# A change to a kernel

A Trainium2 kernel in Tile. Each change is traced through the code before it is run; then its result is given, and at the end why.

## The inputs

From the reference program:

~~~python
D_MODEL = 1024
BATCH = 1
SEQ = 1024
DEPTH = 1
CHUNK = 64
PLE_DIM = 256
MIX_WIDTH = D_MODEL // 2
N_BRANCH = 3
A_HEAD_DIM = 64
A_HEADS = MIX_WIDTH // A_HEAD_DIM
A_LEFT_CHUNKS = 8
A_BAND = (A_LEFT_CHUNKS + 1) * CHUNK
REL_CLIP = 128
B_KERNEL = 31
C_HEAD_DIM = 128
C_HEADS = MIX_WIDTH // C_HEAD_DIM
C_CONV = 4
D_FF = 4 * D_MODEL
ALPHA = (2 * DEPTH) ** 0.25
BETA = (8 * DEPTH) ** -0.25
LN_EPS = 1e-5
RMS_EPS = 1e-6
NEG_INF = -1e30
IN_SIZES = ([MIX_WIDTH] * 3
            + [2 * MIX_WIDTH]
            + [MIX_WIDTH] * 4
            + [C_HEADS] * 2
            + [D_MODEL] * N_BRANCH)
IN_WIDTH = sum(IN_SIZES)
kernel_name = "hybrid_streaming_encoder_block"
_first_inputs = setup_inputs
_narrow_inputs = setup_inputs
~~~

## The kernel

This version passes the check below. Parts that the changes do not touch are left out, as marked.

~~~python
import math
from contextlib import ExitStack
import concourse.bass as bass
import concourse.tile as tile
from concourse import mybir
from concourse.masks import make_identity
from concourse._compat import with_exitstack
F32 = mybir.dt.float32
F32R = mybir.dt.float32r
AF = mybir.ActivationFunctionType
ALU = mybir.AluOpType
AX = mybir.AxisListType
P = 128
T = 1024
D = 1024
NT = T // P
NK = D // P
MIX = 512
NH = 8
HD = 64
CH = 4
# ... lines 22 to 29 left out
MAXF = 3e38
O_QA, O_KA, O_VA, O_UB = 0, 512, 1024, 1536
O_QC, O_KC, O_VC, O_ZC, O_BC = 2560, 3072, 3584, 4096, 4608
O_GATE = (4616, 5640, 6664)
def bc_last(ap, n):
    return bass.AP(tensor=ap.tensor, offset=ap.offset, ap=[list(a) for a in ap.ap] + [[0, n]])
def bc_mid(ap, n):
    a = [list(x) for x in ap.ap]
    return bass.AP(tensor=ap.tensor, offset=ap.offset, ap=[a[0], [0, n]] + a[1:])
def rows_bcast(ap, n):
    a = [list(x) for x in ap.ap]
    return bass.AP(tensor=ap.tensor, offset=ap.offset, ap=[[0, P], [1, n]])
@with_exitstack
def hybrid_block(ctx, tc, x, xT, pT, w_in, relb, conv_w, conv_b, cln_g, cln_b, dnw, a_log, dt_bias,
                 norm_g, w_branch, w_out, ln1_g, ln1_b, w_up, w_down, w_pg, w_pp, ln2_g, ln2_b, out,
                 stop=None, dbg=None):
    nc = tc.nc
    V, S, G, PE, SY = nc.vector, nc.scalar, nc.gpsimd, nc.tensor, nc.sync
# ... lines 48 to 54 stand in the diff
        if scoped[0] is not None:
            scoped[0].close()
        st = ExitStack()
        pool = st.enter_context(tc.tile_pool(name=name, bufs=1))
        scoped[0] = st
        def alloc(shape, dt, tag, bufs, name):
            return pool.tile(shape, dt, tag=tag, bufs=bufs, name=name)
# ... lines 62 to 76 stand in the diff
    V.memset(ones, 1.0)
    triU = cst.tile([P, P], F32, name="triU")
    G.affine_select(out=triU, in_=ones, pattern=[[1, P]], compare_op=ALU.is_ge, fill=0.0, base=0,
                    channel_multiplier=-1)
    nhalf = cst.tile([P, 64], F32, name="nhalf")
    V.memset(nhalf, -0.5)
    def cload(src, shape, name):
        t = cst.tile(shape, F32, name=name)
        SY.dma_start(t, src)
# ... lines 86 to 109 stand in the diff
        def __init__(self, ps_ap, n):
            self.ps, self.n, self.i = ps_ap, n, 0
# ... lines 112 to 133 stand in the diff
            xh, xl = acts[k0 + k]
            acc.mm(xh[:, tsl], wh[:, k, cs])
            acc.mm(xh[:, tsl], wl[:, k, cs])
            acc.mm(xl[:, tsl], wh[:, k, cs])
    def pow_mh(dst, src, n):
        G.tensor_tensor(dst, src, nhalf[:, :n], ALU.pow)
    xs = []
    for k in range(NK):
        raw = slot([P, T], name=f"xr{k}")
        SY.dma_start(raw, xT[k * P:(k + 1) * P, :])
        xh = slot([P, T], F32R, name=f"xh{k}")
        xl = slot([P, T], F32R, name=f"xl{k}")
        S.activation(xh, raw, AF.Copy)
        split_lo(V, xl, raw, xh)
        xs.append((xh, xl))
    adt = cst.tile([P, 8], F32, name="adt")
    SY.dma_start(adt[:, 0:4], rows_bcast(a_log, 4))
    SY.dma_start(adt[:, 4:8], rows_bcast(dt_bias, 4))
    dnw_s = cload(dnw, [P, 12, KC], "dnw_s")
    cw_s = cload(conv_w, [P, 4, KB], "cw_s")
# ... lines 154 to 164 stand in the diff
    def v_proj(g):
        vt = [slot([P, 2, 4, P], F32R, name=f"v{g}_{i}") for i in range(4)]
        cols = 264 if g == 0 else 256
        ws = []
        for k0 in (0, 4):
            src = wview(w_in, k0, 4, O_VA + 256 * g, 256)
            if g == 0:
                src = [src, wview(w_in, k0, 4, O_BC, 8)]
            ws.append(wload(src, 4, cols, f"wv{g}{k0}"))
        for t in range(NT):
            pv = bank("pj", name="pv")
            acc = Acc(pv[:, :cols], 24)
            for i, k0 in enumerate((0, 4)):
                mm_a(acc, xs, ws[i], 4, k0, slice(t * P, t * P + P))
            pvv = pv[:, :256].rearrange("p (h d) -> p h d", h=4)
            hi = vt[t // 2][:, t % 2, :, 0:HD]
            S.activation(hi, pvv, AF.Copy)
            split_lo(V, vt[t // 2][:, t % 2, :, HD:P], pvv, hi)
            if g == 0:
                V.tensor_copy(ba[:, t, :], pv[:, 256:264])
        return vt
    def qk_proj(p):
        qs = [slot([P, T], F32R, name=f"q{2*p+e}") for e in range(2)]
# ... lines 188 to 288 stand in the diff
            return cst.tile([P, CH, NT], F32, name=name)
        bl = ba[:, :, 0:4].rearrange("p c h -> p h c")
        al = ba[:, :, 4:8].rearrange("p c h -> p h c")
        beta, u, g, e, w1, gc, egc, edec, egl, nbe = [vt(n) for n in
                                                      ("beta", "dn_u", "dn_g", "dn_e", "dn_w", "gc", "egc",
                                                       "edec", "egl", "nbe")]
        S.activation(beta, bl, AF.Sigmoid)
        V.tensor_tensor(u, al, bc_last(adt[:, 4:8], NT), ALU.add)
        V.tensor_scalar(e, u, -1.0, None, ALU.mult)
        V.tensor_tensor(e, u, e, ALU.max)
        S.activation(e, e, AF.Exp, scale=-1.0)
# ... lines 300 to 311 left out
        pg = bank("m", name="pg")
# ... lines 313 to 318 left out
        S.activation(egl.rearrange("p h c -> p (h c)"), pg[:, 32:64], AF.Exp)
        S.activation(edec, edec, AF.Exp)
        S.activation(egc, gc, AF.Exp)
        V.tensor_tensor(nbe, beta, egc, ALU.mult)
        V.tensor_scalar(nbe, nbe, -1.0, None, ALU.mult)
        vec.update(beta=beta, gc=gc, egc=egc, edec=edec, egl=egl, nbe=nbe)
    def dn_proj(h):
# ... lines 326 to 335 stand in the diff
            for s_ in (1, 2, 3):
                V.scalar_tensor_tensor(acc[:, s_:], raw[:, :T - s_], cw[:, 3 - s_:4 - s_], acc[:, s_:],
                                       ALU.mult, ALU.add)
            S.activation(acc, acc, AF.Silu)
            res.append(acc)
# ... lines 341 to 347 stand in the diff
            for hf in range(2):
                sq = dn([P, 512], F32, "sd", 6, "sq")
                S.activation(sq[:, :512], qkv[i][:, 512 * hf:512 * hf + 512], AF.Square)
                for c4 in range(4):
                    col = i * 8 + hf * 4 + c4
                    PE.matmul(ssp[:, col:col + 1], lhsT=sq[:, c4 * P:(c4 + 1) * P], rhs=ones[:, 0:1],
                              start=True, stop=True)
        vecs = mp.tile([P, 4, NT], F32, tag="vecs", bufs=2, name="vecs")
# ... lines 356 to 372 left out
        blk_d = dr.tile([NT, 4, 32, 32], F32, name=f"blk{h}")
        inv_d = dr.tile([NT, 4, 32, 32], F32, name=f"inv{h}")
        LT = slot([P, T], name=f"LT{h}")
        aT = slot([P, T], name=f"aT{h}")
        for hf in range(2):
            sl = slice(512 * hf, 512 * hf + 512)
# ... lines 379 to 385 left out
            G.affine_select(out=ch3(DT), in_=ch3(DT), pattern=[[0, 4], [1, P]], compare_op=ALU.is_ge,
                            fill=0.0, base=0, channel_multiplier=-1)
            kk = bank("m", name="kk")
# ... lines 389 to 392 left out
            V.tensor_tensor(LT[:, sl], LT[:, sl], bcast(2, hf), ALU.mult)
            V.tensor_tensor(qT[:, sl], qT[:, sl], bcast(0, hf), ALU.mult)
            kq = bank("m", name="kq")
            for c4 in range(4):
                cs = slice((hf * 4 + c4) * P, (hf * 4 + c4 + 1) * P)
                PE.matmul(kq[:, c4 * P:(c4 + 1) * P], lhsT=kT[:, cs], rhs=qT[:, cs], start=True, stop=True)
            V.tensor_tensor(aT[:, sl], kq, DT, ALU.mult)
            S.activation(bg, bg, AF.Exp)
# ... lines 401 to 406 stand in the diff
        X = dn([P, T], F32, "X", 1, "X")
        tm = dn([P, 256], F32, "tm", 1, "tm")
        V.memset(X[:NB, :], 0.0)
        Xa = X[:NB, :]
        diag = bass.AP(tensor=Xa.tensor, offset=Xa.offset, ap=[list(Xa.ap[0]), [33, 32]])
        V.memset(diag, 1.0)
        X3 = X[:NB, :].rearrange("p (r c) -> p r c", c=32)
        for jj in range(31):
            nr, ncol = 31 - jj, jj + 1
            L = M[:NB, jj * 32 + jj + 1:jj * 32 + 32]
            R = X3[:, jj, 0:ncol]
            tv = tm[:NB, :nr * ncol].rearrange("p (r c) -> p r c", c=ncol)
            V.tensor_tensor(tv, bc_last(L, ncol), bc_mid(R, nr), ALU.mult)
# ... lines 420 to 426 stand in the diff
            for c4 in range(4):
                c = hf * 4 + c4
                PE.transpose(tp[:, c4 * P:(c4 + 1) * P], kT[:, c * P:(c + 1) * P], ident)
            V.tensor_tensor(ch3(kdec)[:, c8, :], ch3(tp), bc_last(vec["edec"][:, h, c8], P), ALU.mult)
            V.tensor_tensor(ch3(kbe)[:, c8, :], ch3(tp), bc_last(vec["nbe"][:, h, c8], P), ALU.mult)
            tp = bank("m", name="tv")
            for c4 in range(4):
# ... lines 434 to 439 stand in the diff
        for d in range(4):
            SY.dma_start(T4[32 * d:32 * d + 32, :, 32 * d:32 * d + 32], inv_d[:, d].rearrange("c i j -> i c j"))
        TT = slot([P, T], name=f"TT{h}")
        TT4 = ch3(TT)
        WT = slot([P, T], name=f"WT{h}")
        for hf in range(2):
            cs = slice(hf * 4, hf * 4 + 4)
# ... lines 447 to 455 left out
            py = bank("m", name="py")
# ... lines 457 to 470 left out
            py = bank("m", name="py2")
            for c4 in range(4):
                c = hf * 4 + c4
                PE.matmul(py[0:64, c4 * 64:(c4 + 1) * 64], lhsT=T3[64:128, c * P:c * P + 64],
                          rhs=TT[64:128, c * P + 64:c * P + 128], start=True, stop=True)
            V.tensor_scalar(TT4[0:64, cs, 64:128], py.rearrange("p (c d) -> p c d", d=64)[0:64, 0:4, :],
                            -1.0, None, ALU.mult)
            pw = bank("m", name="pw")
            for c4 in range(4):
                c = hf * 4 + c4
# ... lines 481 to 487 stand in the diff
        st = None
        for c in range(NT):
            cs = slice(c * P, (c + 1) * P)
            pb = bank("m", name="scan")
            pb2 = bank("m", name="scano")
            pv, pss, po = pb[:, 0:P], pb[:, P:2 * P], pb2[:, 0:P]
            PE.matmul(pv, lhsT=o["TT"][:, cs], rhs=o["vb"][:, cs], start=True, stop=(c == 0))
            if c > 0:
                PE.matmul(pv, lhsT=o["WT"][:, cs], rhs=st, start=False, stop=True)
                PE.matmul(po, lhsT=o["qg"][:, cs], rhs=st, start=True, stop=False)
            vn = mp.tile([P, P], F32, tag="vn", bufs=2, name="vn")
            V.tensor_copy(vn, pv)
            if c < NT - 1:
                PE.matmul(pss, lhsT=o["kdec"][:, cs], rhs=vn, start=True, stop=True)
                ns = mp.tile([P, P], F32, tag="S", bufs=3, name="S")
                if c == 0:
                    V.tensor_copy(ns, pss)
                else:
                    V.scalar_tensor_tensor(ns, st, vec["egl"][:, h, c:c + 1], pss, ALU.mult, ALU.add)
                st = ns
            PE.matmul(po, lhsT=o["aT"][:, cs], rhs=vn, start=(c == 0), stop=True)
# ... lines 509 to 555 stand in the diff
        for i in range(4):
            acc = slot([P, T], name=f"cv{i}")
            cv.append(acc)
            V.tensor_scalar(acc, glu[i], cw_s[:, i, KB - 1:KB], cb_s[:, i:i + 1], ALU.mult, ALU.add)
            yield
            for s_ in range(1, KB):
                V.scalar_tensor_tensor(acc[:, s_:], glu[i][:, :T - s_], cw_s[:, i, KB - 1 - s_:KB - s_],
                                       acc[:, s_:], ALU.mult, ALU.add)
                yield
    def ln_stats(chunks, tag):
        n = len(chunks)
        st = tiny([P, 2, 6], "bst")
# ... lines 568 to 571 left out
        V.tensor_scalar(mv[:, 2:3], mv[:, 1:2], LN_EPS, None, ALU.add)
        pow_mh(mv[:, 3:4], mv[:, 2:3], 1)
        return mv
    def b_norm(cv):
        for t in range(NT):
            ts_ = slice(t * P, t * P + P)
            tp = bank("m", name="tb")
# ... lines 579 to 590 stand in the diff
            SY.dma_start(yb_d[:, :, ts_].rearrange("i p t -> p i t"),
                         yb[:, :512].rearrange("p (i t) -> p i t", i=4))
    def after(inst, prev):
        if prev is not None:
            tc.add_manual_dep(inst.ins, prev.ins.name, mybir.DependencyInfo(
                mybir.DependencyClass.NoSync, mybir.DependencyReason.DATA), reason="slot order")
    def yload(dram, prev):
        res = []
        for i in range(4):
            hi = slot([P, T], F32R, name="yh")
# ... lines 601 to 607 stand in the diff
            res.append((hi, lo))
# ... lines 609 to 642 stand in the diff
                S.activation(mh, mix[d], AF.Copy)
# ... lines 644 to 685 stand in the diff
        mv = ln_stats([t[:, 0:512], t[:, 512:1024]], "l")
        V.tensor_scalar(t, t, mv[:, 0:1], mv[:, 3:4], ALU.subtract, ALU.mult)
        V.tensor_tensor(t, t, g, ALU.mult)
        ge.tensor_tensor(t, t, b, ALU.add)
    xv = x.rearrange("(t p) d -> p t d", p=P)
# ... lines 691 to 697 stand in the diff
            for i, w in enumerate(ws):
                mm_a(acc, mixs, w, kt, kt * i, slice(t * P, t * P + P))
            V.scalar_tensor_tensor(x1[t][:, c0:c0 + ncol], xr[:, :ncol], ALPHA, po[:, :ncol], ALU.mult, ALU.add)
            if per_t is not None:
                per_t(t)
    def ln1_t(t):
        layer_norm(x1[t], lg, lb, G)
        ts_ = slice(t * P, t * P + P)
        for q in range(2):
            tp = bank("pj", name="tx1")
            for i in range(4):
                d = 4 * q + i
                PE.transpose(tp[:, i * P:(i + 1) * P], x1[t][:, d * P:(d + 1) * P], ident)
            for i in range(4):
                mh, ml = mixs[4 * q + i]
                S.activation(mh[:, ts_], tp[:, i * P:(i + 1) * P], AF.Copy)
                split_lo(V, ml[:, ts_], tp[:, i * P:(i + 1) * P], mh[:, ts_])
# ... lines 715 to 721 stand in the diff
    ff = phase("ff")
    for f in range(NF):
# ... lines 724 to 739 stand in the diff
            cs = slice(512 * q, 512 * q + 512)
            for t in range(NT):
                pd = bank("m", name="pd")
                mm_a(Acc(pd, 6), hs, w, 2, 0, slice(t * P, t * P + P))
                if f == 0:
# ... lines 745 to 761 stand in the diff
            pg = bank("pj", name="ppg")
            acc = Acc(pg[:, :ncol], 24)
# ... lines 764 to 771 stand in the diff
            if per_t is not None:
                per_t(t)
    def ln2_t(t):
        layer_norm(x1[t], lg, lb, G)
# ... lines 776 to 793 stand in the diff
    i = {k: np.asarray(v) for k, v in inputs.items()}
    rel = np.clip(np.arange(P)[:, None] + 512 - np.arange(640)[None, :], -128, 128) + 128
    a = dict(
        x=i["x"][0], xT=i["x"][0].T, pT=i["p"][0, 0].T, w_in=i["w_in"][0],
# ... lines 798 to 807 left out
def kernel(**inputs):
# ... lines 809 to 814 left out
    for name, a in layout(inputs).items():
        arrays[f"in_{name}_dram"] = a
        args.append(nc.dram_tensor(f"in_{name}_dram", a.shape, mybir.dt.from_np(a.dtype),
# ... lines 818 to 823 left out
~~~

## The check

Each version is built for the chip and then run in the instruction-level simulator with its race detector on. The run must end, and the outputs must be finite and agree with the reference within bounds. A version can fail by a data race, a semaphore race, a deadlock, NaN or inf, wrong values, a read of memory that it has not written, or a refusal by the build. The simulator fills memory that was never written with NaN and refuses most reads of bytes that still belong to an earlier tile. Tile gives a tile its slot at its first write; tiles of one tag take their slots in the order in which the code first writes them, while other ready work may be reordered; a deadlock over slots is found when the kernel is built.

## Change 1, to the kernel above

~~~diff
--- before.py
+++ after.py
@@ -48,7 +48,6 @@
     cst = ctx.enter_context(tc.tile_pool(name="cst", bufs=1))
     wp = ctx.enter_context(tc.tile_pool(name="wp", bufs=1))
     gp = ctx.enter_context(tc.tile_pool(name="gp", bufs=1))
-    sp = ctx.enter_context(tc.tile_pool(name="sp", bufs=1))
     mp = ctx.enter_context(tc.tile_pool(name="mp", bufs=1))
     scoped = [None]
     def phase(name):
@@ -62,15 +61,14 @@
         return alloc
     ps = ctx.enter_context(tc.tile_pool(name="ps", bufs=1, space=bass.MemoryType.PSUM))
     dr = ctx.enter_context(tc.tile_pool(name="dr", bufs=1, space=bass.MemoryType.DRAM))
-    NSLOT = 30
+    NSLOT = 29
     def slot(shape, dt=F32, name="g"):
         return gp.tile(shape, dt, tag="g", bufs=NSLOT, name=name)
-    def stile(name):
-        return sp.tile([P, 512], F32, tag="s", bufs=5, name=name)
     def tiny(shape, name):
         return mp.tile(shape, F32, tag="tiny", bufs=16, name=name)
+    NBANK = {"pj": 2, "fj": 2, "m": 4}
     def bank(tag, shape=(P, 512), name="b"):
-        return ps.tile(list(shape), F32, tag=tag, bufs=4, name=name)
+        return ps.tile(list(shape), F32, tag=tag, bufs=NBANK[tag], name=name)
     ident = cst.tile([P, P], F32, name="ident")
     make_identity(nc, ident)
     ones = cst.tile([P, P], F32, name="ones")
@@ -86,24 +84,26 @@
         return t
     def split_lo(eng, lo, src, hi):
         eng.tensor_tensor(lo, src, hi.bitcast(F32), ALU.subtract)
-    def wload(src, kt, cols, name):
+    def wload(src, kt, cols, name, tag="w", width=1056, bufs=(2, 3)):
         n = kt * cols
-        raw = wp.tile([P, 1056], F32, tag="wr", bufs=2, name=name + "r")
-        hi = wp.tile([P, 1056], F32R, tag="wh", bufs=4, name=name + "h")
-        lo = wp.tile([P, 1056], F32R, tag="wl", bufs=4, name=name + "l")
+        raw = wp.tile([P, width], F32, tag=tag + "r", bufs=bufs[0], name=name + "r")
+        hi = wp.tile([P, width], F32R, tag=tag + "h", bufs=bufs[1], name=name + "h")
+        lo = wp.tile([P, width], F32R, tag=tag + "l", bufs=bufs[1], name=name + "l")
+        return wsplit(src, raw, hi, lo, kt, cols)
+    def wsplit(src, raw, hi, lo, kt, cols):
+        n = kt * cols
         rv = raw[:, :n].rearrange("p (k c) -> p k c", k=kt)
-        if isinstance(src, list):
-            c0 = 0
-            for s in src:
-                w = s.shape[-1]
-                SY.dma_start(rv[:, :, c0:c0 + w], s)
-                c0 += w
-        else:
-            SY.dma_start(rv, src)
+        c0 = 0
+        for s in (src if isinstance(src, list) else [src]):
+            w = s.shape[-1]
+            SY.dma_start(rv[:, :, c0:c0 + w], s)
+            c0 += w
         S.activation(hi[:, :n], raw[:, :n], AF.Copy)
         split_lo(G, lo[:, :n], raw[:, :n], hi[:, :n])
         return (hi[:, :n].rearrange("p (k c) -> p k c", k=kt),
                 lo[:, :n].rearrange("p (k c) -> p k c", k=kt))
+    def fload(src, kt, cols, name):
+        return wload(src, kt, cols, name, "f", 512, (2, 2))
     def wview(w, k0, kt, c0, cols):
         return w[k0 * P:(k0 + kt) * P, c0:c0 + cols].rearrange("(k p) c -> p k c", p=P)
     class Acc:
@@ -112,22 +112,18 @@
         def mm(self, lhsT, rhs):
             PE.matmul(self.ps, lhsT=lhsT, rhs=rhs, start=(self.i == 0), stop=(self.i == self.n - 1))
             self.i += 1
-    def mm_b(acts, w, kt, halves=(0, 1), tag="pj", name="pj", wc=slice(0, P)):
+    def mm_b(acts, w, kt, tag="pj", name="pj", wc=slice(0, P)):
         wh, wl = w
-        res = []
-        for h in halves:
-            res.append(bank(tag, name=name))
-        accs = [Acc(r, 3 * kt) for r in res]
-        for k in range(kt):
-            xh, xl = acts[k]
-            for a, h in zip(accs, halves):
-                sl = slice(h * 512, h * 512 + 512)
+        for h in range(2):
+            r = bank(tag, name=name)
+            a = Acc(r, 3 * kt)
+            sl = slice(h * 512, h * 512 + 512)
+            for k in range(kt):
+                xh, xl = acts[k]
                 a.mm(wh[:, k, wc], xh[:, sl])
                 a.mm(wh[:, k, wc], xl[:, sl])
-            for a, h in zip(accs, halves):
-                sl = slice(h * 512, h * 512 + 512)
                 a.mm(wl[:, k, wc], xh[:, sl])
-        return res
+            yield h, sl, r
     def mm_a(acc, acts, w, kt, k0, tsl, cs=slice(None)):
         wh, wl = w
         for k in range(kt):
@@ -154,11 +150,11 @@
     cb_s = cload(conv_b, [P, 4], "cb_s")
     cg_s = cload(cln_g, [P, 4], "cg_s")
     cbb_s = cload(cln_b, [P, 4], "cbb_s")
-    ng_s = cst.tile([P, P], F32, name="ng_s")
-    SY.dma_start(ng_s, rows_bcast(norm_g, P))
+    ng_s = cload(norm_g.rearrange("a (p o) -> p (a o)", o=1), [P, 1], "ng_s")
     ya_d = dr.tile([4, P, T], F32, name="ya_d")
     yb_d = dr.tile([4, P, T], F32, name="yb_d")
     yc_d = dr.tile([4, P, T], F32, name="yc_d")
+    z_d = dr.tile([4, P, T], F32, name="z_d")
     sg_d = dr.tile([3, NK, P, T], F32, name="sg_d")
     ba = cst.tile([P, NT, 8], F32, name="ba")
     nbmask = None
@@ -188,101 +184,111 @@
         kh = [slot([P, T], F32R, name=f"kh{2*p+e}") for e in range(2)]
         kl = slot([P, T], F32R, name=f"kl{p}")
         w = wload(wview(w_in, 0, NK, O_QA + P * p, P), NK, P, f"wq{p}")
-        pq = mm_b(xs, w, NK, name="pq")
-        for h in range(2):
-            sl = slice(512 * h, 512 * h + 512)
+        for h, sl, pq in mm_b(xs, w, NK, name="pq"):
             for e in range(2):
                 a, b = (slice(0, 64), slice(64, 128)) if e == 0 else (slice(64, 128), slice(0, 64))
-                S.activation(qs[e][a, sl], pq[h][a, :], AF.Copy, scale=-0.125)
-                V.scalar_tensor_tensor(qs[e][b, sl], pq[h][a, :], -0.125, qs[e][a, sl].bitcast(F32),
+                S.activation(qs[e][a, sl], pq[a, :], AF.Copy, scale=-0.125)
+                V.scalar_tensor_tensor(qs[e][b, sl], pq[a, :], -0.125, qs[e][a, sl].bitcast(F32),
                                        ALU.mult, ALU.subtract)
         w = wload(wview(w_in, 0, NK, O_KA + P * p, P), NK, P, f"wk{p}")
-        pk = mm_b(xs, w, NK, name="pk")
-        for h in range(2):
-            sl = slice(512 * h, 512 * h + 512)
+        for h, sl, pk in mm_b(xs, w, NK, name="pk"):
             for e in range(2):
                 a, b = (slice(0, 64), slice(64, 128)) if e == 0 else (slice(64, 128), slice(0, 64))
-                S.activation(kh[e][a, sl], pk[h][a, :], AF.Copy)
-                S.activation(kh[e][b, sl], pk[h][a, :], AF.Copy)
-                split_lo(V, kl[a, sl], pk[h][a, :], kh[e][a, sl])
+                S.activation(kh[e][a, sl], pk[a, :], AF.Copy)
+                S.activation(kh[e][b, sl], pk[a, :], AF.Copy)
+                split_lo(V, kl[a, sl], pk[a, :], kh[e][a, sl])
         return qs, kh, kl
+    def attn_scores(p, e, j, qs, kh, kl, nb):
+        own = slice(0, 64) if e == 0 else slice(64, 128)
+        res = []
+        for b in (2 * j, 2 * j + 1):
+            nk = P * min(b + 1, 5)
+            k0 = P * max(0, b - 4)
+            bo = 640 - nk
+            cuts = [(0, nk)] if nk <= 512 else [(0, 320), (320, 640)]
+            st = at([P, 640], F32, "st", 5, "st")
+            mx = tiny([P, 4], "mx")
+            for ci, (c0, c1) in enumerate(cuts):
+                sc = bank("m", name="sc")
+                n = c1 - c0
+                PE.matmul(sc[:, :n], lhsT=qs[e][:, b * P:b * P + P], rhs=kh[e][:, k0 + c0:k0 + c1],
+                          start=True, stop=False)
+                PE.matmul(sc[:, :n], lhsT=qs[e][own, b * P:b * P + P], rhs=kl[own, k0 + c0:k0 + c1],
+                          start=False, stop=True)
+                V.tensor_tensor_reduce(out=st[:, c0:c1], in0=sc[:, :n], in1=nb[:, bo + c0:bo + c1],
+                                       scale=1.0, scalar=(MAXF if ci == 0 else mx[:, ci - 1:ci]),
+                                       op0=ALU.add, op1=ALU.min, accum_out=mx[:, ci:ci + 1])
+            nm = len(cuts) - 1
+            S.activation(st[:, :nk], st[:, :nk], AF.Exp, scale=-1.0, bias=mx[:, nm:nm + 1],
+                         accum_out=mx[:, 2:3])
+            V.reciprocal(mx[:, 3:4], mx[:, 2:3])
+            G.tensor_scalar(st[:, :nk], st[:, :nk], mx[:, 3:4], 1.0, ALU.mult, ALU.mult)
+            res.append((st, k0 // P))
+        return res
+    def attn_out(p, e, j, sts, vt, ya):
+        h = 2 * p + e
+        own = slice(0, 64) if e == 0 else slice(64, 128)
+        b0, b1 = 2 * j, 2 * j + 1
+        lo_k = max(0, b0 - 4)
+        full = [kb for kb in range(lo_k, b1) if kb >= max(0, b1 - 4)]
+        only0 = [kb for kb in range(lo_k, b1) if kb < max(0, b1 - 4)]
+        groups = []
+        for i in range(0, len(full), 2):
+            groups.append([(kb, q) for kb in full[i:i + 2] for q in (0, 1)])
+        tail = [(kb, 0) for kb in only0] + [(b1, 1)]
+        if len(groups[-1]) == 2:
+            groups[-1] = groups[-1] + tail
+        else:
+            groups.append(tail)
+        tiles = []
+        for gr in groups:
+            tp = bank("m", name="tp")
+            for i, (kb, q) in enumerate(gr):
+                st, kfirst = sts[q]
+                PE.transpose(tp[:, i * P:(i + 1) * P], st[:, (kb - kfirst) * P:(kb - kfirst + 1) * P], ident)
+            n = P * len(gr)
+            ph = at([P, 512], F32R, "ph", 2, "ph")
+            pl = at([P, 512], F32R, "pl", 2, "pl")
+            S.activation(ph[:, :n], tp[:, :n], AF.Copy)
+            split_lo(V, pl[:, :n], tp[:, :n], ph[:, :n])
+            tiles.append((gr, ph, pl))
+            if len(tiles) == 1:
+                po = bank("m", name="po")
+                n_mm = 2 * (len(full) + len(tail))
+                cnt = 0
+            i = 0
+            while i < len(gr):
+                kb, q = gr[i]
+                lhs = vt[kb // 2][:, kb % 2, h % 4, :]
+                wdt = 2 if i + 1 < len(gr) and gr[i + 1][0] == kb else 1
+                oc = slice(0, 256) if wdt == 2 else slice(q * P, q * P + P)
+                for pp_ in (ph, pl):
+                    PE.matmul(po[:, oc], lhsT=lhs, rhs=pp_[:, i * P:(i + wdt) * P],
+                              start=(cnt == 0), stop=(cnt == n_mm - 1), skip_group_check=True)
+                    cnt += 1
+                i += wdt
+        tmp = at([P, 256], F32, "yt", 1, "yt")
+        S.activation(tmp[0:64, :], po[64:128, :256], AF.Copy)
+        V.tensor_tensor(ya[own, j * 256:(j + 1) * 256], po[0:64, :256], tmp[0:64, :], ALU.add)
     def attn_pair(p, qs, kh, kl, vt):
         ya = slot([P, T], name=f"ya{p}")
+        prev = None
         for e in range(2):
             h = 2 * p + e
-            own, oth = (slice(0, 64), slice(64, 128)) if e == 0 else (slice(64, 128), slice(0, 64))
             nb = at([P, 640], F32, "nb", 2, f"nb{h}")
             SY.dma_start(nb, relb[h])
             G.tensor_scalar(nb, nb, -1.0, 1.0, ALU.mult, ALU.mult)
             G.memset(nb[0:64, 576:640], BIG)
             G.memset(nb[64:128, 0:64], BIG)
             for j in range(4):
-                pt_src = []
-                for b in (2 * j, 2 * j + 1):
-                    nk = P * min(b + 1, 5)
-                    k0 = P * max(0, b - 4)
-                    bo = 640 - nk
-                    cuts = [(0, nk)] if nk <= 512 else [(0, 320), (320, 640)]
-                    st = at([P, 640], F32, "st", 3, "st")
-                    mx = tiny([P, 4], "mx")
-                    for ci, (c0, c1) in enumerate(cuts):
-                        sc = bank("m", name="sc")
-                        n = c1 - c0
-                        PE.matmul(sc[:, :n], lhsT=qs[e][:, b * P:b * P + P], rhs=kh[e][:, k0 + c0:k0 + c1],
-                                  start=True, stop=False)
-                        PE.matmul(sc[:, :n], lhsT=qs[e][own, b * P:b * P + P], rhs=kl[own, k0 + c0:k0 + c1],
-                                  start=False, stop=True)
-                        V.tensor_tensor_reduce(out=st[:, c0:c1], in0=sc[:, :n], in1=nb[:, bo + c0:bo + c1],
-                                               scale=1.0, scalar=(MAXF if ci == 0 else mx[:, ci - 1:ci]),
-                                               op0=ALU.add, op1=ALU.min, accum_out=mx[:, ci:ci + 1])
-                    nm = len(cuts) - 1
-                    S.activation(st[:, :nk], st[:, :nk], AF.Exp, scale=-1.0, bias=mx[:, nm:nm + 1],
-                                 accum_out=mx[:, 2:3])
-                    V.reciprocal(mx[:, 3:4], mx[:, 2:3])
-                    G.tensor_scalar(st[:, :nk], st[:, :nk], mx[:, 3:4], 1.0, ALU.mult, ALU.mult)
-                    pt_src.append((st, k0 // P, nk // P))
-                b0, b1 = 2 * j, 2 * j + 1
-                lo_k = max(0, b0 - 4)
-                full = [kb for kb in range(lo_k, b1) if kb >= max(0, b1 - 4)]
-                only0 = [kb for kb in range(lo_k, b1) if kb < max(0, b1 - 4)]
-                groups = []
-                for i in range(0, len(full), 2):
-                    groups.append([(kb, q) for kb in full[i:i + 2] for q in (0, 1)])
-                tail = [(kb, 0) for kb in only0] + [(b1, 1)]
-                if len(groups[-1]) == 2:
-                    groups[-1] = groups[-1] + tail
-                else:
-                    groups.append(tail)
-                po = bank("m", name="po")
-                n_mm = 2 * (len(full) + len(tail))
-                cnt = 0
-                for gr in groups:
-                    tp = bank("m", name="tp")
-                    for i, (kb, q) in enumerate(gr):
-                        st, kfirst, _ = pt_src[q]
-                        PE.transpose(tp[:, i * P:(i + 1) * P],
-                                     st[:, (kb - kfirst) * P:(kb - kfirst + 1) * P], ident)
-                    n = P * len(gr)
-                    ph = at([P, 512], F32R, "ph", 2, "ph")
-                    pl = at([P, 512], F32R, "pl", 2, "pl")
-                    S.activation(ph[:, :n], tp[:, :n], AF.Copy)
-                    split_lo(V, pl[:, :n], tp[:, :n], ph[:, :n])
-                    i = 0
-                    while i < len(gr):
-                        kb, q = gr[i]
-                        lhs = vt[kb // 2][:, kb % 2, h % 4, :]
-                        wdt = 2 if i + 1 < len(gr) and gr[i + 1][0] == kb else 1
-                        oc = slice(0, 256) if wdt == 2 else slice(q * P, q * P + P)
-                        for pp_ in (ph, pl):
-                            PE.matmul(po[:, oc], lhsT=lhs, rhs=pp_[:, i * P:(i + wdt) * P],
-                                      start=(cnt == 0), stop=(cnt == n_mm - 1), skip_group_check=True)
-                            cnt += 1
-                        i += wdt
-                tmp = at([P, 256], F32, "yt", 1, "yt")
-                S.activation(tmp[0:64, :256], po[64:128, :256], AF.Copy)
-                V.tensor_tensor(ya[own, j * 256:(j + 1) * 256], po[0:64, :256], tmp[0:64, :256], ALU.add)
+                sts = attn_scores(p, e, j, qs, kh, kl, nb)
+                if prev is not None:
+                    attn_out(*prev)
+                    yield
+                prev = (p, e, j, sts, vt, ya)
+        yield
+        attn_out(*prev)
         SY.dma_start(ya_d[p], ya)
-        return ya
     vec = {}
     def dn_vectors():
         def vt(name):
@@ -326,10 +332,9 @@
         res = []
         for i, off in enumerate((O_QC, O_KC, O_VC)):
             w = wload(wview(w_in, 0, NK, off + P * h, P), NK, P, f"wc{h}{i}")
-            pp = mm_b(xs, w, NK, name="pc")
             raw = slot([P, T], name="raw")
-            for hf in range(2):
-                S.activation(raw[:, 512 * hf:512 * hf + 512], pp[hf], AF.Copy)
+            for _, sl, pp in mm_b(xs, w, NK, name="pc"):
+                S.activation(raw[:, sl], pp, AF.Copy)
             cw = dnw_s[:, 4 * i + h, :]
             acc = slot([P, T], name=f"c{i}{h}")
             V.tensor_scalar(acc, raw, cw[:, 3:4], None, ALU.mult)
@@ -341,7 +346,7 @@
         return res
     def ch3(t):
         return t.rearrange("p (c i) -> p c i", i=P)
-    def dn_prep(h, qkv):
+    def dn_s1(h, qkv):
         qT, kT, vT = qkv
         ssp = bank("m", name="ssp")
         for i in range(2):
@@ -401,6 +406,9 @@
             G.tensor_tensor(qT[:, sl], qT[:, sl], bg, ALU.mult)
         for d in range(4):
             SY.dma_start(blk_d[:, d].rearrange("c j i -> j c i"), ch3(LT)[32 * d:32 * d + 32, :, 32 * d:32 * d + 32])
+        return dict(qT=qT, kT=kT, vT=vT, LT=LT, aT=aT, blk_d=blk_d, inv_d=inv_d)
+    def dn_inv(h, o):
+        kT, vT, blk_d, inv_d = o["kT"], o["vT"], o["blk_d"], o["inv_d"]
         NB = 32
         M = dn([P, T], F32, "M", 1, "M")
         SY.dma_start(M[:NB, :], blk_d.rearrange("c d j i -> (c d) (j i)"))
@@ -420,7 +428,7 @@
             V.tensor_tensor(X3[:, jj + 1:32, 0:ncol], X3[:, jj + 1:32, 0:ncol], tv, ALU.subtract)
         SY.dma_start(inv_d.rearrange("c d i j -> (c d) (i j)"), X[:NB, :])
         kdec = slot([P, T], name=f"kdec{h}")
-        kbe = slot([P, T], name=f"kbe{h}")
+        kbe = dn([P, T], F32, "kbe", 1, f"kbe{h}")
         for hf in range(2):
             c8 = slice(hf * 4, hf * 4 + 4)
             tp = bank("m", name="tk")
@@ -434,6 +442,9 @@
                 c = hf * 4 + c4
                 PE.transpose(tp[:, c4 * P:(c4 + 1) * P], vT[:, c * P:(c + 1) * P], ident)
             V.tensor_tensor(ch3(vT)[:, c8, :], ch3(tp), bc_last(vec["beta"][:, h, c8], P), ALU.mult)
+        o.update(kdec=kdec, kbe=kbe)
+    def dn_s2(h, o):
+        LT, kbe, inv_d = o["LT"], o["kbe"], o["inv_d"]
         T3 = slot([P, T], name="T3")
         G.memset(T3, 0.0)
         T4 = ch3(T3)
@@ -481,7 +492,7 @@
                 PE.matmul(pw[:, c4 * P:(c4 + 1) * P], lhsT=kbe[:, c * P:(c + 1) * P],
                           rhs=TT[:, c * P:(c + 1) * P], start=True, stop=True)
             S.activation(WT[:, 512 * hf:512 * hf + 512], pw, AF.Copy)
-        return dict(qg=qT, aT=aT, kdec=kdec, vb=vT, TT=TT, WT=WT)
+        o.update(qg=o["qT"], vb=o["vT"], TT=TT, WT=WT)
     def dn_scan(h, o):
         O = slot([P, T], name=f"O{h}")
         ss = tiny([P, 8], "ss")
@@ -509,47 +520,32 @@
             S.activation(O[:, cs], po, AF.Copy)
             S.activation(po, po, AF.Square, accum_out=ss[:, c:c + 1])
         return O, ss
-    def z_proj(grp):
-        zs = [slot([P, NT, P], name=f"z{grp}{i}") for i in range(2)]
-        ws = [wload(wview(w_in, k0, 4, O_ZC + 256 * grp, 256), 4, 256, f"wz{grp}{k0}") for k0 in (0, 4)]
-        for t in range(NT):
-            pz = bank("pj", name="pz")
-            acc = Acc(pz[:, :256], 24)
-            for i, k0 in enumerate((0, 4)):
-                mm_a(acc, xs, ws[i], 4, k0, slice(t * P, t * P + P))
-            for hh in range(2):
-                S.activation(zs[hh][:, t, :], pz[:, hh * P:hh * P + P], AF.Silu)
-        for hh in range(2):
-            G.tensor_tensor(zs[hh], zs[hh], bc_mid(ng_s[:, :], NT), ALU.mult)
-        return zs
-    def dn_out(h, O, ss, z):
+    def dn_out(h, O, ss):
         V.tensor_scalar(ss, ss, 1.0 / P, RMS_EPS, ALU.mult, ALU.add)
         r = tiny([P, 8], "r")
         pow_mh(r, ss, 8)
         for hf in range(2):
             sl = slice(512 * hf, 512 * hf + 512)
             c8 = slice(4 * hf, 4 * hf + 4)
+            z = dn([P, 512], F32, "z", 1, "z")
+            SY.dma_start(z, z_d[h][:, sl])
             V.tensor_tensor(ch3(O)[:, c8, :], ch3(O)[:, c8, :], bc_last(r[:, c8], P), ALU.mult)
-            G.tensor_tensor(ch3(O)[:, c8, :], ch3(O)[:, c8, :], z[:, c8, :], ALU.mult)
             tp = bank("m", name="to")
             for c4 in range(4):
                 c = hf * 4 + c4
                 PE.transpose(tp[:, c4 * P:(c4 + 1) * P], O[:, c * P:(c + 1) * P], ident)
-            S.activation(O[:, sl], tp, AF.Copy)
+            V.scalar_tensor_tensor(O[:, sl], tp, ng_s[:, 0:1], z, ALU.mult, ALU.mult)
             SY.dma_start(yc_d[h][:, sl], O[:, sl])
     def b_proj():
         glu = []
         for i in range(4):
+            t = slot([P, T], name=f"glu{i}")
             w = wload(wview(w_in, 0, NK, O_UB + MIX + P * i, P), NK, P, f"wg{i}")
-            pg = mm_b(xs, w, NK, name="pg")
-            sg = [stile("sg") for _ in range(2)]
-            for hf in range(2):
-                S.activation(sg[hf][:, :512], pg[hf], AF.Sigmoid)
+            for _, sl, pg in mm_b(xs, w, NK, name="pg"):
+                S.activation(t[:, sl], pg, AF.Sigmoid)
             w = wload(wview(w_in, 0, NK, O_UB + P * i, P), NK, P, f"wa{i}")
-            pa = mm_b(xs, w, NK, name="pa")
-            t = slot([P, T], name=f"glu{i}")
-            for hf in range(2):
-                V.tensor_tensor(t[:, 512 * hf:512 * hf + 512], pa[hf], sg[hf][:, :512], ALU.mult)
+            for _, sl, pa in mm_b(xs, w, NK, name="pa"):
+                V.tensor_tensor(t[:, sl], pa, t[:, sl], ALU.mult)
             glu.append(t)
         return glu
     def b_conv_ops(glu, cv):
@@ -579,12 +575,12 @@
             for i in range(4):
                 PE.transpose(tp[:, i * P:(i + 1) * P], cv[i][:, ts_], ident)
             mv = ln_stats([tp], "b")
-            nm = stile("nm")
+            nm = ms([P, 512], F32, "nm", 2, "nm")
             V.tensor_scalar(nm[:, :512], tp, mv[:, 0:1], mv[:, 3:4], ALU.subtract, ALU.mult)
             tq = bank("m", name="tq")
             for i in range(4):
                 PE.transpose(tq[:, i * P:(i + 1) * P], nm[:, i * P:(i + 1) * P], ident)
-            yb = stile("yb")
+            yb = ms([P, 512], F32, "yb", 2, "yb")
             for i in range(4):
                 S.activation(yb[:, i * P:(i + 1) * P], tq[:, i * P:(i + 1) * P], AF.Silu,
                              scale=cg_s[:, i:i + 1], bias=cbb_s[:, i:i + 1])
@@ -601,7 +597,7 @@
             lo = slot([P, T], F32R, name="yl")
             for hf in range(2):
                 sl = slice(512 * hf, 512 * hf + 512)
-                t = stile("yld")
+                t = ms([P, 512], F32, "yld", 2, "yld")
                 after(SY.dma_start(t[:, :512], dram[i][:, sl]), prev)
                 S.activation(hi[:, sl], t[:, :512], AF.Copy)
                 split_lo(V, lo[:, sl], t[:, :512], hi[:, sl])
@@ -609,34 +605,37 @@
         return res
     mix = [None] * NK
     mixs = [None] * NK
-    def gate_work():
-        for b in (0, 2, 1):
-            for d in range(NK):
-                w = wload(wview(w_in, 0, NK, O_GATE[b] + P * d, P), NK, P, f"wgt{b}{d}")
-                pg = mm_b(xs, w, NK, name="pgate")
-                for hf in range(2):
-                    sg = stile("sgt")
-                    S.activation(sg[:, :512], pg[hf], AF.Sigmoid)
-                    SY.dma_start(sg_d[b, d][:, 512 * hf:512 * hf + 512], sg[:, :512])
-                yield
+    def side_proj(off, func, dst, name):
+        ws = [fload(wview(w_in, k0, 4, off, P), 4, P, name) for k0 in (0, 4)]
+        for h in range(2):
+            r = bank("fj", name="fj")
+            a = Acc(r, 24)
+            sl = slice(512 * h, 512 * h + 512)
+            for k in range(NK):
+                (wh, wl), kk = ws[k // 4], k % 4
+                xh, xl = xs[k]
+                a.mm(wh[:, kk, :], xh[:, sl])
+                a.mm(wh[:, kk, :], xl[:, sl])
+                a.mm(wl[:, kk, :], xh[:, sl])
+            t = fs([P, 512], F32, "fs", 2, "fs")
+            S.activation(t, r, func)
+            SY.dma_start(dst[:, sl], t)
     def merge(b, dram, prev, first, last):
         ys = yload(dram, prev)
         wb = None
         for d in range(NK):
             if d % 2 == 0:
                 wb = wload(wview(w_branch[b], 0, 4, P * d, 256), 4, 256, f"wbr{b}{d}")
-            py = mm_b(ys, wb, 4, name="pbr", wc=slice((d % 2) * P, (d % 2) * P + P))
             if first:
                 mix[d] = slot([P, T], name=f"mix{d}")
-            for hf in range(2):
-                sl = slice(512 * hf, 512 * hf + 512)
-                sg = stile("sgl")
-                SY.dma_start(sg[:, :512], sg_d[b, d][:, sl])
+            for hf, sl, py in mm_b(ys, wb, 4, name="pbr", wc=slice((d % 2) * P, (d % 2) * P + P)):
+                sg = ms([P, 512], F32, "sgl", 4, "sgl")
+                SY.dma_start(sg, sg_d[b, d][:, sl])
                 if first:
-                    prev = V.tensor_tensor(mix[d][:, sl], py[hf], sg[:, :512], ALU.mult)
+                    prev = V.tensor_tensor(mix[d][:, sl], py, sg, ALU.mult)
                 else:
-                    V.tensor_tensor(sg[:, :512], py[hf], sg[:, :512], ALU.mult)
-                    prev = V.tensor_tensor(mix[d][:, sl], mix[d][:, sl], sg[:, :512], ALU.add)
+                    V.tensor_tensor(sg, py, sg, ALU.mult)
+                    prev = V.tensor_tensor(mix[d][:, sl], mix[d][:, sl], sg, ALU.add)
             if last:
                 mh = slot([P, T], F32R, name=f"mh{d}")
                 ml = slot([P, T], F32R, name=f"ml{d}")
@@ -644,42 +643,51 @@
                 split_lo(V, ml, mix[d], mh)
                 mixs[d] = (mh, ml)
         return prev
-    gates = gate_work()
-    def fill(n):
-        for _ in range(n):
-            next(gates, None)
+    fpool = ctx.enter_context(tc.tile_pool(name="fp", bufs=1))
+    def fs(shape, dt, tag, bufs, name):
+        return fpool.tile(shape, dt, tag=tag, bufs=bufs, name=name)
+    with tc.high_priority(offset=-1000000):
+        for h in range(CH):
+            side_proj(O_ZC + P * h, AF.Silu, z_d[h], f"fz{h}")
+        for b in (0, 2, 1):
+            for d in range(NK):
+                side_proj(O_GATE[b] + P * d, AF.Sigmoid, sg_d[b, d], f"fg{b}{d}")
     at = phase("at")
     vt0 = v_proj(0)
     dn_vectors()
-    attn_pair(0, *qk_proj(0), vt0)
-    attn_pair(1, *qk_proj(1), vt0)
-    vt1 = v_proj(1)
-    attn_pair(2, *qk_proj(2), vt1)
-    attn_pair(3, *qk_proj(3), vt1)
-    FA, FD = 0, 2
+    for p in range(4):
+        if p == 2:
+            vt0 = v_proj(1)
+        for _ in attn_pair(p, *qk_proj(p), vt0):
+            pass
     dn = phase("dn")
-    zs = None
-    for h in range(CH):
-        qkv = dn_proj(h)
-        st = dn_prep(h, qkv)
-        O, ss = dn_scan(h, st)
-        if h % 2 == 0:
-            zs = z_proj(h // 2)
-        dn_out(h, O, ss, zs[h % 2])
-        fill(FD)
+    def dn_a(h):
+        return dn_s1(h, dn_proj(h))
+    def dn_b(h, o):
+        dn_s2(h, o)
+        dn_out(h, *dn_scan(h, o))
+    st = [None] * CH
+    st[0] = dn_a(0)
+    dn_inv(0, st[0])
+    for h in range(1, CH):
+        st[h] = dn_a(h)
+        dn_b(h - 1, st[h - 1])
+        dn_inv(h, st[h])
     glu = b_proj()
+    dn_b(CH - 1, st[CH - 1])
+    ms = phase("ms")
     cv = []
     for _ in b_conv_ops(glu, cv):
         pass
-    fill(24)
-    b_norm(cv)
     prev = merge(0, ya_d, None, True, False)
     prev = merge(2, yc_d, prev, False, False)
+    b_norm(cv)
     merge(1, yb_d, prev, False, True)
     def load_rows(src):
         t = slot([P, D], name="lnp")
         SY.dma_start(t, rows_bcast(src, D))
         return t
+    eo = phase("eo")
     lg, lb = load_rows(ln1_g), load_rows(ln1_b)
     x1 = [slot([P, D], name=f"x1_{t}") for t in range(NT)]
     def layer_norm(t, g, b, ge):
@@ -691,7 +699,7 @@
     def out_cols(c0, ncol, ws, per_t):
         kt = NK // len(ws)
         for t in range(NT):
-            xr = stile("xres")
+            xr = eo([P, 512], F32, "xres", 4, "xres")
             SY.dma_start(xr[:, :ncol], xv[:, t, c0:c0 + ncol])
             po = bank("m", name="pout")
             acc = Acc(po[:, :ncol], 24)
@@ -715,7 +723,10 @@
     for c0 in (0, 256):
         ws = [wload(wview(w_out, k0, 4, c0, 256), 4, 256, f"wo{c0}{k0}") for k0 in (0, 4)]
         out_cols(c0, 256, ws, None)
-    ws = [wload(wview(w_out, k0, 2, 512, 512), 2, 512, f"wo5{k0}") for k0 in (0, 2, 4, 6)]
+    ws = [wload(wview(w_out, k0, 2, 512, 512), 2, 512, "wo5") for k0 in (0, 2, 4)]
+    raw = eo([P, T], F32, "rawx", 1, "rawx")
+    ws.append(wsplit(wview(w_out, 6, 2, 512, 512), raw, slot([P, T], F32R, name="hix"),
+                     slot([P, T], F32R, name="lox"), 2, 512))
     out_cols(512, 512, ws, ln1_t)
     x1s = mixs
     NF = DFF // 256
@@ -724,16 +735,14 @@
         hs = []
         for i in range(2):
             w = wload(wview(w_up, 0, NK, (2 * f + i) * P, P), NK, P, f"wu{f}{i}")
-            pu = mm_b(x1s, w, NK, name="pu")
             hh = slot([P, T], F32R, name="hh")
             hl = ff([P, T], F32R, "hl", 4, "hl")
-            for hf in range(2):
-                sl = slice(512 * hf, 512 * hf + 512)
-                r = stile("r")
-                S.activation(r[:, :512], pu[hf], AF.Relu)
-                S.activation(hh[:, sl], r[:, :512], AF.Square)
-                V.tensor_tensor(r[:, :512], r[:, :512], r[:, :512], ALU.mult)
-                split_lo(V, hl[:, sl], r[:, :512], hh[:, sl])
+            for _, sl, pu in mm_b(x1s, w, NK, name="pu"):
+                r = ff([P, 512], F32, "r", 4, "r")
+                S.activation(r, pu, AF.Relu)
+                S.activation(hh[:, sl], r, AF.Square)
+                V.tensor_tensor(r, r, r, ALU.mult)
+                split_lo(V, hl[:, sl], r, hh[:, sl])
             hs.append((hh, hl))
         for q in range(2):
             w = wload(wview(w_down, 2 * f, 2, 512 * q, 512), 2, 512, f"wd{f}{q}")
@@ -745,17 +754,18 @@
                     V.scalar_tensor_tensor(x1[t][:, cs], x1[t][:, cs], ALPHA, pd, ALU.mult, ALU.add)
                 else:
                     V.tensor_tensor(x1[t][:, cs], x1[t][:, cs], pd, ALU.add)
+    pf = phase("pf")
     pts = []
     for k in range(2):
-        raw = slot([P, T], name="pr")
+        raw = pf([P, T], F32, "pr", 1, "pr")
         SY.dma_start(raw, pT[k * P:(k + 1) * P, :])
-        hi = slot([P, T], F32R, name="ph")
-        lo = slot([P, T], F32R, name="pl")
+        hi = pf([P, T], F32R, "pth", 2, "pth")
+        lo = pf([P, T], F32R, "ptl", 2, "ptl")
         S.activation(hi, raw, AF.Copy)
         split_lo(V, lo, raw, hi)
         pts.append((hi, lo))
     lg, lb = load_rows(ln2_g), load_rows(ln2_b)
-    def pe_cols(c0, ncol, ws, wpp, per_t):
+    def pe_cols(c0, ncol, ws, wpp, wc, per_t):
         kt = NK // len(ws)
         for t in range(NT):
             ts_ = slice(t * P, t * P + P)
@@ -764,8 +774,10 @@
             for i, w in enumerate(ws):
                 mm_a(acc, x1s, w, kt, kt * i, ts_)
             pp = bank("m", name="ppp")
-            mm_a(Acc(pp[:, :ncol], 6), pts, wpp[0], 2, 0, ts_, wpp[1])
-            sg = stile("spe")
+            acc = Acc(pp[:, :ncol], 6)
+            for k in range(2):
+                mm_a(acc, pts, wpp[k], 1, k, ts_, wc)
+            sg = pf([P, 512], F32, "spe", 2, "spe")
             S.activation(sg[:, :ncol], pg[:, :ncol], AF.Sigmoid)
             V.tensor_tensor(sg[:, :ncol], pp[:, :ncol], sg[:, :ncol], ALU.mult)
             V.tensor_tensor(x1[t][:, c0:c0 + ncol], x1[t][:, c0:c0 + ncol], sg[:, :ncol], ALU.add)
@@ -776,18 +788,15 @@
         SY.dma_start(out[t * P:(t + 1) * P, :], x1[t])
     for q, c0 in enumerate((0, 256)):
         if q == 0:
-            wpp0 = wload(wview(w_pp, 0, 2, 0, 512), 2, 512, "wpp0")
+            wpp = [fload(wview(w_pp, k, 1, 0, 512), 1, 512, f"wpp{k}") for k in range(2)]
         ws = [wload(wview(w_pg, k0, 4, c0, 256), 4, 256, f"wpg{c0}{k0}") for k0 in (0, 4)]
-        pe_cols(c0, 256, ws, (wpp0, slice(256 * q, 256 * q + 256)), None)
-    raw = slot([P, T], name="wppr")
-    SY.dma_start(raw.rearrange("p (k c) -> p k c", k=2), wview(w_pp, 0, 2, 512, 512))
-    whi = slot([P, T], F32R, name="wpph")
-    wlo = slot([P, T], F32R, name="wppl")
-    S.activation(whi, raw, AF.Copy)
-    split_lo(V, wlo, raw, whi)
-    wpp1 = (whi.rearrange("p (k c) -> p k c", k=2), wlo.rearrange("p (k c) -> p k c", k=2))
-    ws = [wload(wview(w_pg, k0, 2, 512, 512), 2, 512, f"wpg5{k0}") for k0 in (0, 2, 4, 6)]
-    pe_cols(512, 512, ws, (wpp1, slice(None)), ln2_t)
+        pe_cols(c0, 256, ws, wpp, slice(256 * q, 256 * q + 256), None)
+    wpp = [fload(wview(w_pp, k, 1, 512, 512), 1, 512, f"wpq{k}") for k in range(2)]
+    ws = [wload(wview(w_pg, k0, 2, 512, 512), 2, 512, "wpg5") for k0 in (0, 2, 4)]
+    raw = pf([P, T], F32, "pr", 1, "rawx")
+    ws.append(wsplit(wview(w_pg, 6, 2, 512, 512), raw, slot([P, T], F32R, name="hix"),
+                     slot([P, T], F32R, name="lox"), 2, 512))
+    pe_cols(512, 512, ws, wpp, slice(None), ln2_t)
     scoped[0].close()
 def layout(inputs):
     import numpy as np
~~~

### Trace

1. Hunks in order.
 - Pool `sp` is removed. `NSLOT` goes 30→29. `bank` takes pj 2, fj 2, m 4.
 - `wload` gains tag, width and bufs, with hi/lo down from 4 to 3. `wsplit` and `fload` are new.
 - `mm_b` becomes a generator with one bank per half.
 - `ng_s` becomes `[P,1]`, and `z_d` is added.
 - Attention splits into `attn_scores` and `attn_out`, pipelined by one step. `st` goes 3→5.
 - `dn_prep` splits into `dn_s1`, `dn_inv` and `dn_s2`. `kbe` moves into the dn pool.
 - `z_proj` is replaced by `side_proj`, and `dn_out` now multiplies after the transpose.
 - `b_proj` gates in place.
 - Scratch tiles move to phases `ms`, `eo`, `ff`, `pf`.
 - Gates are issued up front inside `tc.high_priority(offset=-1000000)`.
 - `b_norm` moves behind two merges.
 - The last quarter of the 512-wide weights goes through `wsplit`. `w_pp` is loaded per k.

2. PSUM count. 2+2+4 = 8 banks of `[P,512]` F32, each 2 KiB, which is the whole of PSUM. The printed `bank` calls use only "pj", "fj" and "m", so `NBANK[tag]` resolves. The old 4+4 already filled PSUM, so no third tag fitted before.

3. `mm_b`: can a caller leave a half unrun? Every use is a `for`, which exhausts it. Each half makes 3*8 = 24 matmuls on `Acc(r, 24)`, with start at i=0 and stop at i=23. Its bank is read before the third "pj" allocation needs a slot. With `kt`=4 in merge the count is 12.

4. Attention pipeline, j=0: scores fill 2 `st`, and `prev` is None. At j=1 two more are filled (4 live), then `attn_out` for j=0 frees two. Five slots suffice. At the change of e, `prev` carries e=0, j=3 with its own `sts`, and `nb` is not read by `attn_out`. After the loop `attn_out(*prev)` runs before `SY.dma_start(ya_d[p], ya)`. The `for _ in attn_pair(...)` loop drives the generator to its end, so that store is issued.

5. `po` is now created after the first `tp` is evacuated. For j=0: full=[0], tail=[(1,1)], groups=[[(0,0),(0,1),(1,1)]], n_mm=4. The first pair writes `po[:, 0:256]` with start, so the bits of both halves are handled as one group. The tail adds two matmuls on columns 128:256, with stop at cnt=3. For j=3: b0=6, b1=7, full=[3,4,5,6], only0=[2], tail=[(2,0),(7,1)], giving groups of 4, 4 and 2, and n_mm=12 = 2*4+4. Only `po` and one or two `tp` are needed, with four banks available.

6. Slots of tag "g" in attention: xs 16, v 4, q/k 5, ya 1 = 26 of 29. A later pair waits for frees that do not depend on it.

7. Slots in the delta part, the tightest place. After `dn_inv(0)`, kT(0) has had its last printed read, so head 0 keeps qT, vT, LT, aT, kdec = 5. `dn_a(1)` adds qT, kT, vT, LT, aT = 5, with its raws freed. xs 16 makes 26. `dn_s2(0)` adds T3, TT, WT = 29. Is O a 30th? LT and T3 end with `dn_s2`, whose completion does not need O, so O gets a slot at 28. Does the low-priority work holding xs matter? It is already counted as 16. The left-out lines inside `dn_s2` could hold a further slot; none is printed. For the last head: 16 + 5 + glu 4 + 3 = 28.

8. Dn order: `kbe` has one buffer. `dn_inv(1)` writes it after `dn_b(0)` in code, and the readers in `dn_s2(0)` come first. The `kdec` tiles are separate slots. `o.update` provides kdec, qg, vb, TT and WT before `dn_scan` reads them, and aT is in the dict from `dn_s1`. `vT` is rewritten with beta in `dn_inv` before `vb` is used.

9. Merge slots. yload(0) wants 8 while xs 16 + cv 4 may be live, so it waits for xs to retire. xs is read by `side_proj`, which uses only fr/fh/fl, fj and fs tiles plus DRAM, so it never needs a "g" slot and the wait ends. Then cv 4 + ys 8 + mix 8 = 20, and 28 with the next ys. After `b_norm`, the last merge at d=7 has ys 8, mixs 16 and one mix = 25. `yb_d` is written by `b_norm` before merge(1) loads it.

10. Later slots. Output phase: mixs 16 + lg/lb 2 + x1 8 + hix/lox 2 = 28. FF: 24 + hh. Final: 16+8+2+2 = 28. Weights: three `wo5` or `wpg5` fill exactly the 3 hi and 3 lo slots, and the fourth comes from `wsplit`, so there is no cycle. Two `fload` per side projection, and two `wpp`, fit bufs 2.

11. SBUF bytes per partition. Old common part: 122880+10240+42240 = 175360. New: 29*4096 = 118784, w tags 8*4224 = 33792, f tags 6*2048 = 12288, fs 4096, total 168960. Phase at: st 12800, nb 5120, ph+pl 8192, yt 1024 = 27136 (old 22016). Visible dn: sd 12288, X and M 8192, tm 1024, z 2048, kbe 4096 = 27648 (old 21504). Sums: at 196096 against 197376 before; dn 196608 against 196864 before. ms 20480, ff 24576, eo 12288 and pf 24576 are lower still. `ng_s` shrinks the constants too. Any unseen dn tile appears on both sides, so it fits.

12. Gate z. `side_proj` puts weight columns in `lhsT`, so the result is [channel, token], which matches `tp` after transposing O. `ng_s[:, 0:1]` is per channel there. `V.scalar_tensor_tensor(O[:, sl], tp, ng_s[:, 0:1], z, ...)` has one PSUM tensor and one SBUF tensor, which is legal: VectorE takes at most one tensor input from PSUM, according to the Trainium skill's PSUM page. O is overwritten only after the transposes of the same half read it, and Tile orders that.

13. `norm_g.rearrange("a (p o) -> p (a o)", o=1)` needs a two-dimensional `norm_g`. Its shape in `layout` is left out, so this cannot be settled; the pattern itself gives [128,1].

14. DRAM order: z_d and sg_d writes are traced before their reads, and `dr.tile` accesses are tracked, so low priority only delays the readers. The fj/fs chain has no dependency back on a reader. `fpool` is opened before phase "at", so scoped pools nest above it.

15. Tail: `mm_a(acc, pts, wpp[k], 1, k, ts_, wc)` reads `pts[k]` and `wh[:, 0, wc]`, and two calls make 6 matmuls for `Acc(...,6)`. The `wsplit` widths are 2*512 = 1024 = T. No printed `stile` call survives. `ms`, `eo`, `pf` and `fs` are bound before the functions that use them are called.

16. Weighing: no fault was followed to a failure. The riskiest new thing is the slot demand of `dn_s2(0)` beside `dn_a(1)`, exactly 29. It is closed by `NSLOT = 29`, by kT(0) ending in `dn_inv`, and by `kbe` sitting in `dn`. Residual doubt lies in left-out lines (a hidden slot, the shape of `norm_g`) and in the negative priority offset. The forecast is a pass.

Verdict before the run: it passes the check (chance of passing: 82 in 100).

### Result

The version passed the check.

## Why change 1 passed

A near version produced NaN or inf:

~~~text
NonfiniteError: z_d_149 has 65536 nan elements, 100%
~~~

From that version to this one:

~~~diff
--- before.py
+++ after.py
@@ -647,4 +647,10 @@
     def fs(shape, dt, tag, bufs, name):
         return fpool.tile(shape, dt, tag=tag, bufs=bufs, name=name)
+    with tc.high_priority(offset=-1000000):
+        for h in range(CH):
+            side_proj(O_ZC + P * h, AF.Silu, z_d[h], f"fz{h}")
+        for b in (0, 2, 1):
+            for d in range(NK):
+                side_proj(O_GATE[b] + P * d, AF.Sigmoid, sg_d[b, d], f"fg{b}{d}")
     at = phase("at")
     vt0 = v_proj(0)
@@ -674,9 +680,4 @@
     for _ in b_conv_ops(glu, cv):
         pass
-    for h in range(CH):
-        side_proj(O_ZC + P * h, AF.Silu, z_d[h], f"fz{h}")
-    for b in (0, 2, 1):
-        for d in range(NK):
-            side_proj(O_GATE[b] + P * d, AF.Sigmoid, sg_d[b, d], f"fg{b}{d}")
     prev = merge(0, ya_d, None, True, False)
     prev = merge(2, yc_d, prev, False, False)
~~~

The weak place is the DRAM tile `z_d`. `dn_out` reads it with `SY.dma_start(z, z_d[h][:, sl])`, inside `dn_b`, long before the merges. Its only writer is `side_proj`, through `SY.dma_start(dst[:, sl], t)`.

The near version called `side_proj` after the `b_conv_ops` loop, so all four `dn_b` calls had already been traced. Their loads of `z_d` had no earlier write to depend on and took unwritten DRAM, which the simulator fills with NaN. The message fits: 65536 = 128 × 512, one `[P, 512]` half of a head, 100% nan. That this is the load in `dn_out` is likely, since the message names only `z_d_149`. `sg_d` was safe there, because `merge` still came later.

The passing version traces the calls before `phase("at")`, so each `z_d` write precedes its read in the code and the tracked access makes the load wait. `tc.high_priority(offset=-1000000)` appears only to let this work yield to other ready work; it cannot remove that dependency. The low-priority chain uses the tags "fr", "fh", "fl", "fj" and "fs" and reads `xs`, so it needs no slot "g" held by a waiting reader.

The rule comes from the code and the check: dependencies follow code order, and the simulator fills unwritten memory with NaN.

On a chip. No chip run of this version is shown, and a pass in the simulator leaves that open.

The trace in hindsight. Step 14 decided it: "z_d and sg_d writes are traced before their reads". Step 16 ranked the slot count of `dn_s2(0)` as the riskiest place instead; that count, 16 + 5 + 5 + 3 = 29, holds.

Step 9 is false in "so it waits for xs to retire": xs 16 + cv 4 + 8 = 28 fits 29 slots. The squeeze comes with live `glu` tiles, or with the second `mix` tile. Its finding that the wait ends still stands.

The pass settles the doubt of step 13 about the shape of `norm_g`, the hidden slots and space of steps 7 and 11, and the negative offset of step 16. Steps 7, 11 and 13 rested partly on left-out lines. The byte sums recount correctly.

To carry over. When a change routes a value through a DRAM tile and defers its producer, check that the producer's call stands before every read in the code; lower its priority rather than moving the call behind the reader.
